# A change to a kernel

A Trainium2 kernel in raw Bass. Each change is traced through the code before it is run; then its result is given, and at the end why.

## The inputs

From the reference program:

~~~python
D_MODEL = 1024
BATCH = 1
SEQ = 512
DEPTH = 2
GRID_W = 64
MIX_WIDTH = 2 * D_MODEL
FOURIER_WIDTH = MIX_WIDTH // 2
N_FOURIER_GROUPS = 4
FOURIER_GROUP = FOURIER_WIDTH // N_FOURIER_GROUPS
ATTN_WIDTH = MIX_WIDTH - FOURIER_WIDTH
HEAD_DIM = 128
N_Q_HEADS = ATTN_WIDTH // HEAD_DIM
N_KV_HEADS = 2
Q_PER_KV = N_Q_HEADS // N_KV_HEADS
KV_WIDTH = N_KV_HEADS * HEAD_DIM
Q_BLOCK = 128
ROPE_THETA = 10000.0
ROPE_AXIS_DIM = HEAD_DIM // 2
RNN_WIDTH = MIX_WIDTH
N_RNN_BLOCKS = 16
RNN_BLOCK = RNN_WIDTH // N_RNN_BLOCKS
CONV_WIDTH = 4
CONV_LEFT = 2
RG_LRU_C = 8.0
NORM_EPS = 1e-6
EVEN_IN_WIDTH = 2 * FOURIER_WIDTH + ATTN_WIDTH + 2 * KV_WIDTH + ATTN_WIDTH
EVEN_SPLITS = (FOURIER_WIDTH,
               2 * FOURIER_WIDTH,
               2 * FOURIER_WIDTH + ATTN_WIDTH,
               2 * FOURIER_WIDTH + ATTN_WIDTH + KV_WIDTH,
               2 * FOURIER_WIDTH + ATTN_WIDTH + 2 * KV_WIDTH)
DEPTH_2 = 1
CHUNK = 64
EPS = 1e-6
GDN_HEADS = 8
GDN_DK = 128
def setup_inputs(seed=0):
    out = dict(first_inputs(seed))
    for name, value in second_inputs(seed + 1).items():
        if name != "x":
            out[name + "_2"] = value
    return out
def setup_inputs(seed=0):
    import zlib
    import numpy as np
    out = dict(_drawn_inputs(seed))
    spreads = {}
    factors = {'q_gain': 8.0,
     'k_gain': 4.675,
     'gate_a_b': 8.0,
     'gate_x_b': 5.785,
     'gdn_out_norm_w_2': 3.96,
     'hgrn_out_norm_w_2': 2.722,
     'norm_xattn_w_2': 5.196,
     'norm_mem_w_2': 5.15,
     'router_group_b_2': 64.0,
     'router_expert_b_2': 30.743,
     'final_norm_w_2': 7.628,
     'norm_ffn_w_2': 8.0}
    for name, (base, spread) in spreads.items():
        noise = np.random.default_rng([zlib.crc32(name.encode()), seed]).standard_normal(out[name].shape)
        drawn = base * np.exp(spread * noise) if base else spread * noise
        out[name] = jnp.asarray(drawn.astype(out[name].dtype))
    for name, factor in factors.items():
        out[name] = (out[name] * factor).astype(out[name].dtype)
    return out
~~~

## The kernel

This version passes the check below. Parts that the changes do not touch are left out, as marked.

~~~python
from contextlib import ExitStack
import numpy as np
import concourse.bass as bass
from concourse import mybir
F32 = mybir.dt.float32
F32R = mybir.dt.float32r
I32 = mybir.dt.int32
U32 = mybir.dt.uint32
ACT = mybir.ActivationFunctionType
ALU = mybir.AluOpType
AX = mybir.AxisListType
P = 128
SEQ = 512
NT = SEQ // P
D = 1024
KD = D // P
# ... lines 17 to 34 left out
NE = NG * EPG
FF = 512
BLK = 64
NRB = SEQ // BLK
OVER = 2 * SEQ // BLK - 1
BLOCKS = NE + OVER
RAW = 4
# ... lines 42 to 87 left out
def build(nc, io):
    ctx = ExitStack()
    sems = {}
    REUSED = {
# ... lines 92 to 148 left out
        "e_in4": ("x_in3", 80),
# ... lines 150 to 156 left out
        "hnT_dve": ("rg_prod", RB),
        "rt_pe": ("ab_done", 2),
        "hnT_pe": ("g_kvT", 2 * HEADS),
        "rt_taken": ("g_ready", 1),
        "rt_exp": ("l2_inv", 2),
        "y_zero": ("par_in", 16 * 11),
        "pair_T": ("y_odd", KD),
        "pair_turned": ("qkT_done", 3 * NT),
        "pair_S": ("qkT_act", 2 * NT),
        "pair_sum": ("rp_hi", RB // 4),
        "pair_added": ("rp_lo", RB // 4),
        "over_in": ("resid_back", 16),
        "over_added": ("g_M32", 2 * HEADS),
        "rt_act": ("ab_act", 2),
        "summed": ("g_kv", 2 * HEADS),
        "g_intra": ("rg_a", 2 * RB),
        "g_decT": ("conv2_base", 3 * HEADS),
        "g_DT": ("conv_base", RB),
        "cum_out": ("rg_sqrt", 2 * RB // BATCH),
        "cum_saved": ("x_in1", 16),
        "cum_back": ("x_in2", 16),
        "l2_saved": ("x_in3", 16),
        "l2_back": ("x_in0", 16),
    }
    def after(name, n):
        return sem(name), (REUSED[name][1] + n if name in REUSED else n)
    def sem(name):
        if name in REUSED:
            name = REUSED[name][0]
        if name not in sems:
            sems[name] = ctx.enter_context(nc.semaphore(name))
        return sems[name]
    BASE = 16512
    cursor = [BASE]
    def place(name, shape, dtype=F32):
        n = int(np.prod(shape[1:])) * 4
# ... lines 193 to 199 stand in the diff
        w_lo.append(place(f"w_lo{s}", [P, 4, 512], F32R))
    REG = 16384
    regions = cursor[0]
    cursor[0] += 8 * REG
    def view(name, region, shape, dtype=F32, at=0):
        return nc.alloc_sbuf_tensor_at(name, shape, dtype, offset=regions + region * REG + at)
    masks = place("masks", [P, 11, P])
    ident, m_le, m_gt, m_addT, m_addS = (masks[:, k] for k in range(5))
    m_level = [masks[:, 5, 0:HF], masks[:, 5, HF:], masks[:, 6, 0:HF]]
    ident_half = masks[:, 6, HF:]
    m_hgrn, m_before, ones, iota = (masks[:, k] for k in (7, 8, 9, 10))
    rope_at = cursor[0]
    rope = place("rope", [P, 2, NT, HD])
    par = place("par", [P, 104 + 128 + 96])
    PAR1, PAR2 = 104, 104 + 128
    small = place("small", [P, 784])
    mark_a = place("mark_a", [P, 8])
    mark_d = place("mark_d", [P, 2])
    tokid = place("tokid", [P, NT])
    zeros = place("zeros", [P, D // 4])
    assert cursor[0] <= 229344, cursor[0]
    psum = [ctx.enter_context(nc.psum_tensor(f"bank{b}", [P, 512], F32)) for b in range(8)]
    def dram(name, shape):
        return nc.dram_tensor(name, shape, F32, kind="Internal").ap()
    h_dram = dram("h_dram", [SEQ, D])
    hT_dram = nc.dram_tensor("hT_dram", [P, KD, SEQ], F32R, kind="Internal").ap()
    hn_dram = dram("hn_dram", [2 * SEQ + 1, D])
    r_dram = dram("r_dram", [SEQ, D])
    y_dram = dram("y_dram", [2 * SEQ + 1, D])
    y_over = dram("y_over", [2 * SEQ + 1, D])
    l2_dram = dram("l2_dram", [2, HEADS, SEQ])
    cum_dram = dram("cum_dram", [NT * HEADS, P])
    units, panels = [], []
    split_of = []
    def unit(src):
        u = dict(src=src, split=len(split_of), n=len(units))
        split_of.append(u["n"])
        units.append(u)
# ... lines 238 to 241 left out
    def panel(srcs, evac, nj=4):
# ... lines 243 to 246 left out
        p = dict(units=[u["split"] for u in us], evac=evac, nj=nj, done=done_total[0], at=evac_total[evac],
# ... lines 248 to 255 left out
    def two_panels(firsts, lasts, evac):
# ... lines 257 to 262 left out
        for x, (head, end) in enumerate(zip(us, ends)):
            order = [SIDE_BY_SIDE.index((x, j)) + 1 for j in range(NT)]
            panels.append(dict(units=[u["split"] for u in head + [end]], evac=evac, nj=4,
# ... lines 266 to 272 left out
    def wcol(w, c0, k0=0, rows=D):
        return [w[k:k + 512, c0:c0 + 512].rearrange("(k p) n -> p k n", p=P) for k in range(k0, k0 + rows, 512)]
# ... lines 275 to 284 left out
    pn["even_out"] = [panel(wcol(even_out, c, rows=2 * D), "D") for c in (0, 512)]
# ... lines 286 to 289 left out
    oo = [wcol(odd_out, c, rows=RNN) for c in (0, 512)]
    pn["odd_out"] = two_panels([oo[0][:3], oo[1][:3]], [oo[0][3], oo[1][3]], "D")
    TALL = pn["xr"][0]
    OUT0 = panels[pn["odd_out"][0]]["units"][0]
# ... lines 294 to 335 left out
    probs += [nc.alloc_sbuf_tensor_at(f"probs{2 + b}", [P, SEQ], F32, offset=rope_at + 2048 * b) for b in range(2)]
# ... lines 337 to 357 left out
    gs = [[view(f"gs{e}_{k}", r, [P, 2, P], at=at + 1024 * k) for k in range(8)] for e, (r, at) in enumerate(g_at)]
    nm16 = [view(f"nm16_{e}", r, [P, 2, 2, HF], at=at + 3072) for e, (r, at) in enumerate(g_at)]
    below = [view(f"below_{e}", r, [P, 2, 2, HF], at=at + 4096) for e, (r, at) in enumerate(g_at)]
    nm2 = [view(f"nm2_{e}", r, [P, 2, 2, HF], at=at + 5120) for e, (r, at) in enumerate(g_at)]
    g_R = [view(f"g_R_{e}", r, [P, 2, HF], at=at + 6144) for e, (r, at) in enumerate(g_at)]
    g_kS = [view(f"g_kS_{e}", r, [P, 2, P], at=at + 3072) for e, (r, at) in enumerate(g_at)]
    g_vB = [view(f"g_vB_{e}", r, [P, 2, P], at=at + 1024) for e, (r, at) in enumerate(g_at)]
# ... lines 365 to 386 left out
    xv = view("xv", 4, [P, MEM // P, D], at=8192)
    xpT = [view(f"xpT{b}", 7, [P, MEM // P, SEQ], at=4096 * b) for b in range(2)]
    xprobs = [view(f"xprobs{b}", 7, [P, MEM], at=8192 + 1024 * b) for b in range(4)]
    xo_hi, xo_lo = view("xo_hi", 5, [P, KD, SEQ], F32R), view("xo_lo", 6, [P, KD, SEQ], F32R)
    scan_mask = nc.alloc_sbuf_tensor_at("scan_mask", [P, SEQ], F32, offset=rope_at)
    out_norm = nc.alloc_sbuf_tensor_at("out_norm", [P, 2, HD], F32, offset=rope_at + 2048)
    gdn_par = nc.alloc_sbuf_tensor_at("gdn_par", [P, 2, HEADS], F32, offset=rope_at + 3072)
    hnT = view("hnT", 4, [P, KD, SEQ])
    ffn_gain = view("ffn_gain", 7, [P, D])
    w_router = view("w_router", 7, [P, KD, NG + NE], at=4096)
    b_router = view("b_router", 7, [P, NG + NE], at=8192)
    at6 = [0]
    def scratch(name, shape, dtype=F32):
        t = view(name, 6, shape, dtype, at=8192 + at6[0])
        at6[0] += (int(np.prod(shape[1:])) * 4 + 31) // 32 * 32
        assert at6[0] <= 8192
        return t
    logits = scratch("logits", [P, NT, NG + NE])
    hot_g = scratch("hot_g", [P, NT, NG])
    chosen = scratch("chosen", [P, NT, EPG])
    hot_e = scratch("hot_e", [P, 2, NT, EPG])
    experts = scratch("experts", [P, 2, NT, NE])
    both = scratch("both", [P, NT, NE])
    before = scratch("before", [P, NT + 1, NE])
    steps = scratch("steps", [P, 2, NRB - 1])
    pick = scratch("pick", [P, 2, NT * NE])
    iota_neg = scratch("iota_neg", [P, EPG])
    over_e = scratch("over_e", [P, OVER * NE])
    over_n = scratch("over_n", [P, OVER])
    per_e = [scratch(f"per_e{k}", [P, NE]) for k in range(4)]
    per_t = [scratch(f"per_t{k}", [P, 2 * NT]) for k in range(9)]
    weight = scratch("weight", [P, 2, NT])
    NOBODY = 4 * SEQ
    slot_id = scratch("slot_id", [P, 2 * NT])
    row_end = scratch("row_end", [P, 1])
    tok_of = scratch("tok_of", [BLK, BLOCKS + 1], I32)
# ... lines 423 to 429 stand in the diff
            m = (len(split_of) + k) % SPL
            e_hi.append(w_hi[m])
            e_lo.append(w_lo[m])
        else:
            r = (1, 3, 4, 7)[k - 2]
            e_hi.append(view(f"e_hi{k}", r, [P, 4, 512], F32R))
            e_lo.append(view(f"e_lo{k}", r, [P, 4, 512], F32R, at=8192))
    xg = view("xg", 5, [BLK, D])
    bT = view("bT", 5, [P, KD, 2, BLK], F32R, at=4096)
    g_rows, u_rows = (view(n, 5, [P, FF // P, P], at=at) for n, at in (("g_rows", 8192), ("u_rows", 10240)))
    fold = view("fold", 5, [P, BLK], at=12288)
    silu_g, act_h = view("silu_g", 5, [P, FF // P, BLK], at=12544), view("act_h", 5, [P, FF // P, BLK], at=13568)
    aT_hi, aT_lo = view("aT_hi", 6, [P, FF // P, BLK], F32R), view("aT_lo", 6, [P, FF // P, BLK], F32R, at=2048)
    y_rows = view("y_rows", 6, [BLK, D], at=4096)
    PAIR = NE - 2
    y_pair = view("y_pair", 5, [P, D], at=8192)
    pair_of = [scratch(f"pair_of{k}", [P, 2 * NT, 2]) for k in range(2)]
    pair_T, pair_S = (masks[:, k:k + 4].rearrange("p k n -> p (k n)") for k in (1, 5))
    pair_bank = ((0, 1), (2, 4), (5, 6), (3, 7))
    picked = [eraw[t][:].rearrange("p (a b) n -> p a (b n)", a=2) for t in range(NT)]
    last_gain = nc.alloc_sbuf_tensor_at("last_gain", [P, D], F32, offset=rope_at)
    G_EVEN, G_ODD, G_MIX, G_X, G_MEM, CONV_B, LB, LAM = 0, 8, 16, 24, 32, 40, 56, 72
    CONV_W, GATE_AB, GATE_XB, CONV2 = PAR1, PAR1 + 64, PAR1 + 96, PAR2
    SS, RS, DECAY, HALF, LBC, OML, ST, SUMS = 0, 4, 8, 40, 72, 80, 96, 136
    T0, T1, T2, T3 = 200, 232, 264, 296
    ABC, GG, BETA, NBETA, CUM, ECUM, EREST, SB, ELAST, PICK, DEC8 = 328, 392, 424, 456, 488, 520, 552, 584, 616, 648, 712
    qk_gain = small[:, ABC:ABC + 2 * HD].rearrange("p (k d) -> p k d", d=HD)
    def col(c, n=1):
        return small[:, c:c + n]
    def pcol(c, n=1):
        return par[:, c:c + n]
    def f32(ap):
        return ap.bitcast(F32)
    class Chain:
        def __init__(self, eng, name):
            self.eng, self.sem, self.n = eng, sem(name), 0
# ... lines 466 to 481 left out
    for k in range(RAW):
        slot = (len(units) + k) % RAW
        REUSED[f"e_in{k}"] = (f"raw_in{slot}", 16 * len(range(slot, len(units), RAW)))
    unit_free = {u["split"]: u["free"] for u in units}
    apart = {panels[pn["qkv2"][0]]["units"][0]: (view("w_hi_apart", 4, [P, 4, 512], F32R), view("w_lo_apart", 4, [P, 4, 512], F32R, at=8192))}
# ... lines 487 to 493 left out
    r = f = 0
    for name, tiles, features in (("even", NT, KD), ("odd", NT, KD), ("final", NT, 0), ("mix", NT, KD), ("mem", MEM // P, KD),
                                  ("x", NT, KD), ("ffn", NT, 0), ("last", NT, 0)):
        rows_at[name], feat_at[name] = r, f
        r, f = r + tiles, f + features
    def at_row(name, t):
        if name == "final":
            return rows_at["final"] + 2 * t + 1
        if name == "mix":
            return rows_at["final"] + 2 * t + 2
        return rows_at[name] + t + 1
    def norm_bank(name, f):
        base = 4 * (pn[{"even": "f_in", "odd": "xr", "mix": "qkv2", "mem": "xk", "x": "xq"}[name]][0] % 2)
        if name == "mem":
            return psum[base + f // 2][:, (f % 2) * MEM:(f % 2) * MEM + MEM]
        return psum[(base + f) % 8][:]
    def together(eng, k):
        eng.wait_ge(sem("act_stage"), k)
        eng.wait_ge(sem("dve_stage"), k)
    block = ctx.enter_context(nc.Block())
    @block.sync
    def _(sp):
        x_rows = io["x"][0].rearrange("(t p) d -> p t d", p=P)
        def x_tiles(ts):
            for t in ts:
                sp.dma_start(resid[:, t], x_rows[:, t]).then_inc(sem(f"x_in{t}"), 16)
        sp.dma_start(ident, io["c_masks"][0]).then_inc(sem("first_in"), 16)
        sp.dma_start(prow[G_EVEN:G_EVEN + KD, 0], io["even_norm"][0].rearrange("(r p) -> r p", p=P)).then_inc(sem("first_in"), 16)
        x_tiles((0, 1))
        for u in units:
            n, s = u["n"], u["n"] % RAW
            if n == 1:
                x_tiles((2, 3))
            if n >= RAW:
                sp.wait_ge(sem("lo_done"), units[n - RAW]["split"] + 1)
            dst = raw[s][:]
# ... lines 530 to 554 stand in the diff
        fetch(1, 1, DN)
        fetch(2, 2, GU)
        with sp.Fori(2, NE - 1) as e:
            fetch(e + 1, e + 1, GU)
            fetch(e, e, DN)
        fetch(NE - 1, NE - 1, DN)
        together(sp, 23)
        sp.wait_ge(sem("y_saved"), 16 * PAIR)
        sp.wait_ge(sem("gu_lo"), 4 * NE)
        for t in range(NT):
            sp.dma_start(picked[t], y_dram[0:2 * SEQ].rearrange("(a t p) d -> p t a d", p=P, t=NT)[:, t]).then_inc(sem(f"picked{t}"), 16)
        n_over = sp.value_load(over[0:1, OVER:OVER + 1], min_val=0, max_val=OVER)
        with sp.If(n_over > 0):
            sp.wait_ge(*after("pair_added", 2 * NT))
            with sp.Fori(NE, BLOCKS) as b:
                e = sp.value_load(over[0:1, bass.ds(b - NE, 1)], min_val=0, max_val=NE - 1)
                fetch(b, e, GU)
                fetch(b, e, DN, d_done=2)
            sp.wait_ge(sem("y_saved"), 16 * (BLOCKS - 2))
            for t in range(NT):
                sp.dma_start(picked[t], y_over[0:2 * SEQ].rearrange("(a t p) d -> p t a d", p=P, t=NT)[:, t]).then_inc(sem("over_in"), 16)
        out = io["out"][0].rearrange("(t p) d -> p t d", p=P)
        for t in range(NT):
            sp.wait_ge(sem("norm_rows"), at_row("last", t))
            sp.dma_start(out[:, t], resid[:, t]).then_inc(sem("out_saved"), 16)
        sp.wait_ge(*after("out_saved", 16 * NT))
    def raw_arrived(eng, n):
        eng.wait_ge(sem(f"raw_in{n % RAW}"), 16 * (n // RAW + 1))
    @block.gpsimd
    def _(pool):
        def load(dst, src, name):
            pool.dma_start(dst, src).then_inc(sem(name), 16)
        def rows(r, k, src):
            n = src.shape[0]
            load(prow[r:r + n, k], src, "par_in")
        def vec(a):
            return a.rearrange("(r p) -> r p", p=P)
        rows(G_ODD, 0, vec(io["odd_norm"][0]))
        rows(G_MIX, 0, vec(io["norm_mix_w_2"][0]))
        rows(G_X, 0, vec(io["norm_xattn_w_2"][0]))
        rows(G_MEM, 0, vec(io["norm_mem_w_2"][0]))
        rows(CONV_B, 0, vec(io["conv_b"][0]))
        rows(LB, 0, io["hgrn_lb_2"].rearrange("l (r p) -> (l r) p", p=P))
        rows(LAM, 0, io["rglru_lambda"][0].rearrange("l (r p) -> (l r) p", p=P))
        rows(0, 1, io["conv_w"][0].rearrange("l (r p) -> (l r) p", p=P))
        rows(64, 1, io["gate_a_b"][0].rearrange("l r p -> (l r) p"))
        rows(96, 1, io["gate_x_b"][0].rearrange("l r p -> (l r) p"))
        rows(0, 2, io["conv_w_2"][0].rearrange("l (r p) -> (l r) p", p=P))
# ... lines 603 to 626 left out
        def gate_weights(blk):
            for g, w in enumerate(("gate_a_w", "gate_x_w")):
# ... lines 629 to 704 left out
        pool.memset(xg[:], 0.0).then_inc(sem("xg_clear"), 1)
        def gather(b):
            if b:
                pool.wait_ge(sem("x_T"), b)
            pool.indirect_dma_start(out=xg[:], out_offset=None, in_=hn_dram,
                                    in_offset=bass.IndirectOffsetOnAxis(ap=tok_of[:, b:b + 1], axis=0),
                                    bounds_check=2 * SEQ, oob_is_err=False).then_inc(sem("x_rows"), 16)
        def scatter(b):
            pool.wait_ge(sem("y_out"), 2 * b + 2)
            pool.indirect_dma_start(out=y_dram if b < NE else y_over, out_offset=bass.IndirectOffsetOnAxis(ap=tok_of[:, b:b + 1], axis=0),
# ... lines 715 to 732 left out
    def _(pe):
# ... lines 734 to 738 left out
        def gemm_unit(p, ui, act_in, feature, ntok=SEQ, js=None):
            pan = panels[p]
            m = pan["units"][ui]
            last_unit = ui == len(pan["units"]) - 1
            if js is None:
                js = range(pan["nj"])
            if 0 in js:
                pe.wait_ge(sem("lo_done"), m + 1)
            wh, wl = split_to(m)
            for j in js:
                for k in range(4):
# ... lines 750 to 759 left out
                    for x, (st, mv) in enumerate(pairs):
# ... lines 761 to 763 left out
            if not last_unit and pan["nj"] - 1 in js:
# ... lines 765 to 769 left out
        def gemm(ps, act_in, feature, ntok=SEQ):
            for p in ps:
                banks_free(p)
                for ui in range(len(panels[p]["units"])):
                    gemm_unit(p, ui, act_in, feature, ntok)
        def turn(name, t, fs):
            pe.wait_ge(sem("norm_rows"), at_row(name, t))
            for f in fs:
                tr = pe.transpose(norm_bank(name, f)[:, t * P:t * P + P], normed[name][:, t, f * P:f * P + P], ident)
                if t == NT - 1:
                    tr.then_inc(sem("norm_T"), 1)
        def norm(name, after_panels=None):
# ... lines 782 to 785 left out
            for half, p in enumerate(after_panels):
# ... lines 787 to 802 left out
        pe.transpose(psum[0][:, 0:KD], prow[0:KD, 0], ident[0:KD, 0:KD]).then_inc(sem("par_T"), 1)
# ... lines 804 to 809 left out
        def channels(g):
# ... lines 811 to 815 left out
            for x, part in enumerate((RE, RE, IM, IM)):
# ... lines 817 to 830 left out
        for k, n in enumerate((104, 128, 96)):
            pe.transpose(psum[5 + k][:, 0:n], prow[0:n, k], ident[0:n, 0:n]).then_inc(sem("par_T"), 1)
# ... lines 833 to 868 left out
        for t in range(NT):
            pe.wait_ge(sem("rope_done"), t + 1)
            for hg in range(3):
# ... lines 872 to 877 left out
                for h in range(4 * hg, min(4 * hg + 4, NQ + NKV)):
                    src = q_tok[:, t, h * HD:h * HD + HD] if h < NQ else kv_tok[:, t, (h - NQ) * HD:(h - NQ + 1) * HD]
                    tr = pe.transpose(qkT_bank(i)[:, (h % 4) * P:(h % 4) * P + P], src, ident)
# ... lines 881 to 911 left out
        for i in range(n_i):
# ... lines 913 to 919 left out
            for k in range(NT):
                tr = pe.transpose(psum[i % 2][:, k * P:k * P + P], probs[i % 4][:, k * P:k * P + P], ident)
            tr.then_inc(sem("at_tr"), 1)
            for j in {n_i - 3: (0, 1), n_i - 2: (2,), n_i - 1: (3,)}.get(i, ()):
                pe.wait_ge(sem("at_exp"), n_i - 3 + j)
                gemm_unit(pn["even_out"][0], 0, mix, False, js=(j,))
# ... lines 926 to 935 left out
        def tall(p, act_in):
            old = panels[p - 2]
            pe.wait_ge(sem("evac_act" if old["evac"] == "A" else "evac_dve"), old["at"] + old["nj"])
            m = panels[p]["units"][0]
            pe.wait_ge(sem("lo_done"), m + 1)
            wh, wl = split_to(m)
            for j in range(2):
                for k in range(KD):
# ... lines 944 to 946 left out
                    for x, (st, mv) in enumerate(((st_h, ah), (st_l, ah), (st_h, al))):
# ... lines 948 to 966 left out
        def rnn_unit(o, u, js=range(NT)):
# ... lines 968 to 974 left out
            m = pan["units"][u]
            pe.wait_ge(sem("rp_lo"), u + 1)
            pe.wait_ge(sem("lo_done"), m + 1)
            wh, wl = split_to(m)
            for j in js:
                c = slice(j * P, j * P + P)
                for k in range(4):
                    ah, al = rp_hi[:, 4 * u + k, c], rp_lo[:, 4 * u + k, c]
                    for x, (st, mv) in enumerate(((ah, wh[:, k]), (ah, wl[:, k]), (al, wh[:, k]))):
# ... lines 984 to 1005 left out
        def decays():
            pe.wait_ge(sem("ab_lo"), 1)
            for k in range(KD):
                ah, al = hT(k)
                for x, (st, mv) in enumerate(((wab_hi[:, k], ah), (wab_lo[:, k], ah), (wab_hi[:, k], al))):
                    mm = pe.matmul(psum[0][0:2 * HEADS], st, mv, start=k == 0 and x == 0, stop=k == KD - 1 and x == 2)
            mm.then_inc(sem("ab_done"), 1)
        def decays_T():
            pe.wait_ge(sem("ab_act"), 1)
            for t in range(NT):
                tr = pe.transpose(psum[1][:, t * 16:t * 16 + 16], ab_rows[:, t * P:t * P + P], ident[0:16, 0:16])
# ... lines 1017 to 1032 left out
        def two(e, b, at, f, inc=None):
# ... lines 1034 to 1037 left out
        def blocks(e, b, at, f, inc=None):
# ... lines 1039 to 1043 left out
        def two_T(e, b, at, f, inc=None):
            for c in range(2):
                mm = pe.transpose(bank(e, b)[:, at + c * P:at + c * P + P], f(c), ident)
# ... lines 1047 to 1061 left out
        def others(n, es):
            for e in es:
                pe.wait_ge(sem("g_M"), 2 * (n + e) + 2)
                blocks(e, 0, 0, lambda c, r: (gs[e][2][r, c, r], ident[r, r]), "g_NT")
# ... lines 1066 to 1072 left out
        for n, p in enumerate(pn["qkv2"]):
# ... lines 1074 to 1101 left out
        for n in range(0, 2 * HEADS, 4):
# ... lines 1103 to 1127 left out
            for lv in range(2):
                for e in EE:
                    pe.wait_ge(sem(("g_R8", "g_J0")[lv]), n + e + 1)
                    pe.wait_ge(sem(("g_M32", "g_M64")[lv]), n + e + 1)
                    blocks(e, 0, 0, lambda c, r: (g_R[e][r, c], ident[r, r]))
# ... lines 1133 to 1138 left out
            for e in EE:
                pe.wait_ge(sem("g_J1"), n + e + 1)
                for c in range(2):
                    pe.matmul(bank(e, 0)[UP, c * HF:c * HF + HF], g_R[e][UP, c], ident[UP, UP], start=True, stop=True)
# ... lines 1143 to 1188 left out
        def branch(b, w_panels):
# ... lines 1190 to 1192 left out
            for half in range(2):
                last = panels[(pn["og_" + b] + gate)[1 + half]]
                pe.wait_ge(sem("evac_act"), last["at"] + last["nj"])
                for t in range(NT):
                    pe.wait_ge(sem("y_rows"), t + 1 + (NT if b == "b" else 0))
                    for f in range(4):
                        c = (4 * half + f) * P
                        tr = pe.transpose(psum[4 * (gate[1 - half] % 2) + f][:, t * P:t * P + P], o[:, t, c:c + P], ident)
# ... lines 1201 to 1216 left out
        for h in range(HEADS):
            pe.wait_ge(*after("h_kd", h + 1))
            for t in range(NT):
                tr = pe.transpose(psum[h][:, t * P:t * P + P], forget[:, h, t * P:t * P + P], ident)
# ... lines 1221 to 1244 left out
        def from_states(t):
            for h in range(HEADS):
# ... lines 1247 to 1250 left out
                for s, r in enumerate(HALVES):
# ... lines 1252 to 1255 left out
        def from_chunks(t):
            for h in range(HEADS):
                bk, cs = out_bank(t, h)
                for s, r in enumerate(HALVES):
# ... lines 1260 to 1286 left out
        for t in range(MEM // P):
            pe.wait_ge(sem("norm_rows"), at_row("mem", t))
            for f in range(KD):
                tr = pe.transpose(norm_bank("mem", f)[:, t * P:t * P + P], mem_xs[:, t, f * P:f * P + P], ident)
# ... lines 1291 to 1337 left out
        for i in range(n_x):
# ... lines 1339 to 1346 left out
            for m in range(MEM // P):
                tr = pe.transpose(psum[i % 2][:, m * P:m * P + P], xprobs[i % 4][:, m * P:m * P + P], ident)
            tr.then_inc(sem("xa_tr"), 1)
            if i % NT == 1 and i >= NT:
                xattend(i // NT - 1)
            for j in {n_x - 3: (0, 1), n_x - 2: (2,), n_x - 1: (3,)}.get(i, ()):
                pe.wait_ge(*after("xa_exp", n_x - 3 + j))
                gemm_unit(pn["xo"][0], 0, attended, False, js=(j,))
        xattend(XH - 1)
        stage(wait=False)
        gemm_unit(pn["xo"][0], 1, attended, False)
        gemm(pn["xo"][1:2], attended, False)
        stage(wait=False)
        first = 4 * (pn["xo"][0] % 2)
        def turn_ffn(t, fs):
            pe.wait_ge(sem("norm_rows"), at_row("ffn", t))
            for f in fs:
                tr = pe.transpose(psum[(first + f) % 8][:, t * P:t * P + P], xs[:, t, f * P:f * P + P], ident)
                if t == NT - 1:
                    tr.then_inc(sem("hnT_pe"), 1)
        for half, p in enumerate(pn["xo"]):
            pe.wait_ge(sem("evac_dve"), panels[p]["at"] + panels[p]["nj"])
            for t in range(NT - 1):
                turn_ffn(t, range(4 * half, 4 * half + 4))
        turn_ffn(NT - 1, range(KD))
        pe.wait_ge(*after("router_in", 16 * 5))
        R = NG + NE
        for k in range(KD):
            pe.wait_ge(*after(("hnT_act", "hnT_dve")[k % 2], k // 2 + 1))
            for t in range(NT):
                mm = pe.matmul(psum[first][:, t * R:t * R + R], hnT[:, k, t * P:t * P + P], w_router[:, k], start=k + t == 0, stop=k + t == KD + NT - 2)
        mm.then_inc(sem("rt_pe"), 1)
        pe.wait_ge(*after("rt_taken", 1))
        pe.matmul(psum[1][:, 0:(NT + 1) * NE], ones, before[:].rearrange("p t e -> p (t e)"), start=True, stop=False)
        pe.matmul(psum[1][:, 0:NT * NE], m_before, both[:].rearrange("p t e -> p (t e)"), start=False, stop=True).then_inc(sem("rt_pe"), 1)
        pe.wait_ge(*after("rt_taken", 2))
        for n in range(2 * NT):
            mm = pe.matmul(psum[3][0:BLK, 0:BLOCKS + 1], hot_r[:, n], hot_b[:, n], start=n == 0, stop=n == 2 * NT - 1)
        mm.then_inc(sem("rt_pe"), 1)
# ... lines 1386 to 1392 stand in the diff
            pe.wait_ge(sem("x_rows"), 16 * b + 16)
        def gate_up(b, first=False, rows_next=True):
            if not first:
                pe.wait_ge(sem("gu_out"), 2 * b)
            for u in range(4):
                if u == 0:
                    pe.wait_ge(sem("x_lo"), b + 1)
                pe.wait_ge(sem("gu_lo"), 4 * b + u + 1)
                for k in range(4):
                    if rows_next and u == 3 and k == 2:
                        rows_there(b + 1)
                    f = 4 * (u % 2) + k
                    rows = bT[:, f].rearrange("p s r -> p (s r)")
                    pe.matmul(psum[u // 2][:], rows, e_hi[u][:, k], start=f == 0, stop=False)
                    mm = pe.matmul(psum[u // 2][:], rows, e_lo[u][:, k], start=False, stop=f == KD - 1)
                mm.then_inc(sem("gu_used"), 1)
        def acts_T(b, first=False):
            pe.wait_ge(sem("gu_out"), 2 * b + 2)
            if not first:
                pe.wait_ge(sem("e_prod"), b)
            for g, rows in enumerate((g_rows, u_rows)):
                for k in range(FF // P):
                    c = (g * (FF // P) + k) * BLK
                    tr = pe.matmul(psum[4][:, c:c + BLK], rows[:, k], fold[:], start=True, stop=True)
            tr.then_inc(sem("h_T"), 1)
        def down_unit(b, u, done=0):
            hi, lo = e_hi[4 + u], e_lo[4 + u]
            pe.wait_ge(sem("d_lo"), 2 * b + (u + 1 - 2 * done))
            for k in (2 * u, 2 * u + 1):
                for half in range(2):
                    out, w = psum[5 + half][0:BLK], 2 * (k % 2) + half
                    pe.matmul(out, aT_hi[:, k], hi[:, w], start=k == 0, stop=False)
                    pe.matmul(out, aT_hi[:, k], lo[:, w], start=False, stop=False)
                    mm = pe.matmul(out, aT_lo[:, k], hi[:, w], start=False, stop=k == 3)
            mm.then_inc(sem("d_used"), 1)
        def down(b, us=range(2), first=False, done=0):
            if 0 in us:
                pe.wait_ge(sem("h_lo"), b + (1 - done))
                if not first:
                    pe.wait_ge(sem("y_out"), 2 * b)
            for u in us:
                down_unit(b, u, done)
        def last_down():
# ... lines 1436 to 1442 stand in the diff
                    if u == 1:
                        mm.then_inc(sem("d_used"), 1)
        def pair_sums():
            pe.wait_ge(sem("gu_out"), 2 * NE)
            for t in range(NT):
                for half in range(2):
                    pe.wait_ge(sem("y_out"), 2 * NE - 1 + (half if t < NT - 1 else 1))
                    pe.matmul(psum[pair_bank[t][half]][:], pair_S[:, t * P:t * P + P], y_pair[:, 512 * half:512 * half + 512],
                              start=True, stop=True).then_inc(sem("pair_sum"), 1)
        rows_there(0)
        rows_T(0)
        gate_up(0, True)
        rows_T(1)
        pe.wait_ge(*after("pair_T", 1))
        for t in range(NT):
            tr = pe.transpose(psum[7][:, t * P:t * P + P], pair_T[:, t * P:t * P + P], ident)
        tr.then_inc(sem("pair_turned"), 1)
        acts_T(0, True)
        gate_up(1)
        rows_T(2)
        down(0, first=True)
        acts_T(1)
        with pe.Fori(2, NE - 1) as e:
            gate_up(e)
            rows_T(e + 1)
            down(e - 1)
            acts_T(e)
        gate_up(NE - 1, rows_next=False)
        down(NE - 2, (0,))
        acts_T(NE - 1)
        down(NE - 2, (1,))
        last_down()
        pair_sums()
        n_over = pe.value_load(over[0:1, OVER:OVER + 1], min_val=0, max_val=OVER)
        with pe.If(n_over > 0):
            pe.wait_ge(*after("pair_added", 2 * NT))
# ... lines 1479 to 1485 stand in the diff
                down(b, done=1)
    @block.scalar
    def _(act):
        stage_n = [0]
        next_hi = [0]
        def stage(wait=True):
            stage_n[0] += 1
            act.activation(mark_a[0:1, 0:1], mark_a[0:1, 1:2], ACT.Copy).then_inc(sem("act_stage"), 1)
            if wait:
                together(act, stage_n[0])
        def hi_to(m_end):
            while next_hi[0] < min(m_end, len(split_of)):
                m = next_hi[0]
                n = split_of[m]
                raw_arrived(act, n)
                if m >= SPL and m not in apart:
                    act.wait_ge(sem(unit_free[m - SPL][0]), unit_free[m - SPL][1])
                act.activation(split_to(m)[0][:], raw[n % RAW][:], ACT.Copy).then_inc(sem("hi_done"), 1)
                next_hi[0] += 1
        def gemm(ps, evac, ahead=SPL):
            for x, p in enumerate(ps):
                m0 = panels[p]["units"][0]
                hi_to(m0 + 2)
                if x and evac:
                    read(ps[x - 1], x - 1, evac)
                hi_to(m0 + len(panels[p]["units"]))
            if ahead:
                hi_to(next_hi[0] + 1)
            if evac:
                read(ps[-1], len(ps) - 1, evac)
            hi_to(panels[ps[-1]]["units"][-1] + 1 + ahead)
        def read(p, x, evac):
            for j in range(panels[p]["nj"]):
                act.wait_ge(sem("panel_done"), panels[p]["done_at"][j])
                ins = evac(x, j, psum[4 * (p % 2) + j])
                if panels[p]["evac"] == "A":
                    ins.then_inc(sem("evac_act"), 1)
        def to(dst, func=ACT.Copy, **kw):
# ... lines 1524 to 1553 left out
        for k, (r, n, c) in enumerate(((KD, 104 - KD, KD), (0, 128, PAR1), (0, 96, PAR2))):
# ... lines 1555 to 1636 left out
        def sigmoids(blk):
            if blk >= BATCH:
                act.wait_ge(sem("rg_prod"), blk - BATCH + 1)
            for d in range(2):
                it = 2 * blk + d
                for g, dst in enumerate((rr, ri)):
# ... lines 1643 to 1665 left out
        first = panels[TALL]["units"][0]
# ... lines 1667 to 1748 left out
        def gbank(e, b, at=0, n=256):
            return psum[2 * e + b][:, at:at + n].rearrange("p (c j) -> p c j", j=P)
        def halves(e, b, at=0, n=P, r=slice(0, P)):
# ... lines 1752 to 1766 left out
        m = panels[pn["qkv2"][0]]["units"][0]
# ... lines 1768 to 1928 left out
        gemm(pn["xk"], lambda x, j, bank: act.activation(xkT[:, 4 * x + j], bank[:, 0:MEM], ACT.Copy))
        gemm(pn["xv"], to(lambda x, j: xv[:, j, x * 512:x * 512 + 512]))
        norm_T("x", G_X, hT_hi)
        gemm(pn["xq"][0:1], to(lambda x, j: xqT[:, j]))
        act.activation(mark_a[0:1, 3:4], mark_a[0:1, 1:2], ACT.Exp)
        n_x = XH * NT
        def xevac(i):
            h, t = i // NT, i % NT
            act.wait_ge(*after("xa_tr", i + 1))
            if h >= 2:
                act.wait_ge(*after("xa_av", 2 * (h - 2) + 2))
            act.activation(xpT[h % 2][:, :, t * P:t * P + P], psum[i % 2][:, 0:MEM].rearrange("p (k s) -> p k s", s=P),
                           ACT.Copy).then_inc(sem("xa_pT"), 1)
        def xhead_hi(h):
            for c in range(2):
                act.wait_ge(*after("xa_av", 2 * h + c + 1))
                act.activation(xo_hi[:, 2 * h + c], psum[2 + c][:], ACT.Copy).then_inc(sem("xa_hi"), 1)
        for i in range(n_x):
            act.wait_ge(*after("xa_max", i + 1))
            if i >= 4:
                act.wait_ge(*after("xa_tr", i - 3))
            act.activation(xprobs[i % 4][:], psum[4 + i % 4][:, 0:MEM], ACT.Exp, bias=col(T0 + i), scale=XD ** -0.5,
                           accum_out=col(SUMS + i)).then_inc(sem("xa_exp"), 1)
            if i == 2:
                read(pn["xq"][1], 1, to(lambda x, j: xqT[:, 4 + j]))
                stage(wait=False)
            if i >= 2:
                xevac(i - 2)
            if i % NT == 3 and i >= NT:
                xhead_hi(i // NT - 1)
            if i in (4, 8):
                hi_to(next_hi[0] + 1)
        xevac(n_x - 2)
        xevac(n_x - 1)
        xhead_hi(XH - 1)
        stage()
# ... lines 1965 to 1971 stand in the diff
        stage(wait=False)
        norm_rows("ffn", resid, added=pn["xo"][-1])
        for f in range(0, KD, 2):
            act.wait_ge(*after("hnT_pe", f + 1))
            act.activation(hnT[:, f], psum[(4 * (pn["xo"][0] % 2) + f) % 8][:], ACT.Copy).then_inc(sem("hnT_act"), 1)
        gu_hi(0, range(3), True)
        act.wait_ge(*after("rt_exp", 1))
        act.activation(logits[:, :, 0:NG], logits[:, :, 0:NG], ACT.Exp).then_inc(sem("rt_act"), 1)
# ... lines 1980 to 1986 stand in the diff
        act.wait_ge(*after("rt_pe", 1))
        d_hi(0, 0, True)
        d_hi(0, 1, True)
        act.wait_ge(sem("hn_saved"), 16 * 3)
        gu_hi(0, (3,), True)
        stage()
        def gu_out(b, g, first=False):
            act.wait_ge(sem("gu_used"), 4 * b + 2 * g + 2)
            if not first:
                act.wait_ge(sem("h_T"), b)
            act.activation((g_rows, u_rows)[g][:], psum[g][:].rearrange("r (p k) -> r k p", k=FF // P),
                           ACT.Copy).then_inc(sem("gu_out"), 1)
        def silu_of_gate(b, first=False):
            act.wait_ge(sem("h_T"), b + 1)
            if not first:
                act.wait_ge(sem("e_prod"), b)
            act.activation(silu_g[:], psum[4][:, 0:256].rearrange("p (k r) -> p k r", r=BLK), ACT.Silu).then_inc(sem("e_silu"), 1)
        def x_hi(b, first=False):
            act.wait_ge(sem("x_T"), b + 1)
            if not first:
                act.wait_ge(sem("gu_used"), 4 * b)
            act.activation(bT[:, :, 0], psum[2][:].rearrange("p (k r) -> p k r", r=BLK), ACT.Copy).then_inc(sem("x_hi"), 1)
        def h_hi(b, first=False):
            act.wait_ge(sem("e_prod"), b + 1)
            if not first:
                act.wait_ge(sem("d_used"), 2 * b)
            act.activation(aT_hi[:], act_h[:], ACT.Copy).then_inc(sem("h_hi"), 1)
        def y_half(b, u, first=False, done=0):
            act.wait_ge(sem("d_used"), 2 * b + 2)
            if not first:
                act.wait_ge(sem("y_saved"), 16 * (b - done))
            act.activation(y_rows[:, 512 * u:512 * u + 512], psum[5 + u][0:BLK], ACT.Copy).then_inc(sem("y_out"), 1)
        def step(e, y=True, first=False, ahead=True, last_first=False):
            if ahead:
                gu_hi(e + 1, (0,))
            gu_out(e, 0, first)
# ... lines 2023 to 2074 left out
    def _(dve):
# ... lines 2076 to 2083 left out
        def lo_to(m_end):
            while next_lo[0] < min(m_end, len(split_of)):
                m = next_lo[0]
                dve.wait_ge(sem("hi_done"), m + 1)
                dve.tensor_tensor(split_to(m)[1][:], raw[split_of[m] % RAW][:], f32(split_to(m)[0][:]),
                                  ALU.subtract).then_inc(sem("lo_done"), 1)
                next_lo[0] += 1
        def gemm(ps, evac, ahead=SPL, before_last=None, read_last=True):
            for x, p in enumerate(ps):
                m0 = panels[p]["units"][0]
# ... lines 2094 to 2096 left out
                lo_to(m0 + len(panels[p]["units"]))
# ... lines 2098 to 2103 left out
            lo_to(panels[ps[-1]]["units"][-1] + 1 + ahead)
# ... lines 2105 to 2118 left out
        def scale(name, src, t, rows=None, gain=None):
            out = rows if rows is not None else (mem_xs if name == "mem" else normed[name])
# ... lines 2121 to 2127 left out
        def norm_rows(name, src, tiles=range(NT), add=None, **kw):
            for x, t in enumerate(tiles):
# ... lines 2130 to 2323 left out
        first = panels[TALL]["units"][0]
# ... lines 2325 to 2456 left out
        def gbank(e, b, at=0):
# ... lines 2458 to 2460 left out
        def halves(e, b, at=0, r=slice(0, P)):
# ... lines 2462 to 2492 left out
        m = panels[pn["qkv2"][0]]["units"][0]
# ... lines 2494 to 2565 left out
        for t in range(NT):
# ... lines 2567 to 2576 left out
            if t < NT - 1:
# ... lines 2578 to 2581 left out
                for hg in range(2):
                    hs = slice(4 * hg, 4 * hg + 4)
                    dve.wait_ge(*after("s_ds", 2 * t + hg + 1))
                    ds = psum[4 + hg][:].rearrange("p (h d) -> p h d", d=P)
                    if t:
                        dve.tensor_tensor(s_out[:, hs], ds, s_out[:, hs], ALU.add).then_inc(sem("s_new"), 1)
                    else:
                        dve.tensor_copy(s_out[:, hs], ds).then_inc(sem("s_new"), 1)
# ... lines 2590 to 2735 left out
        def gu_lo(b, us):
            for u in us:
                dve.wait_ge(sem("gu_hi"), 4 * b + u + 1)
                dve.tensor_tensor(e_lo[u][:], eraw[u][:], f32(e_hi[u][:]), ALU.subtract).then_inc(sem("gu_lo"), 1)
# ... lines 2740 to 2746 left out
        for a in range(2):
            own(dve.tensor_scalar(slot_id[:, a * NT:a * NT + NT], tokid[:], float(a * SEQ - NOBODY), None, ALU.add))
            own(dve.tensor_scalar(steps[:, a], iota[:, 1:NRB], float(BLK), 0.5 - a, ALU.mult, ALU.add))
        own(dve.tensor_scalar(row_end[:], ident[:, BLK - 1:BLK], float(2 * SEQ - NOBODY), float(NOBODY), ALU.mult, ALU.add))
        own(dve.memset(before[:, 0], 0.0))
        own(dve.tensor_tensor(fold[:], ident[:, 0:BLK], ident[:, BLK:P], ALU.add))
        own.wait()
        gu_lo(0, range(3))
# ... lines 2755 to 2789 left out
        pos, _, first, further, r = per_t[0:5]
# ... lines 2791 to 2819 left out
        own(dve.scalar_tensor_tensor(r[:], further[:], float(-BLK), pos[:], ALU.mult, ALU.add))
# ... lines 2821 to 2824 left out
        for hot, ids, n in ((hot_r, r, BLK), (hot_b, first, BLOCKS + 1)):
# ... lines 2826 to 2836 left out
        own.link(dve.tensor_scalar(tok_of[:], psum[3][0:BLK, 0:BLOCKS + 1], float(NOBODY), row_end[0:BLK], ALU.add, ALU.min))
        stage()
        def d_lo(b, us, done=0):
            for u in us:
                dve.wait_ge(sem("d_hi"), 2 * b + (u + 1 - done))
                dve.tensor_tensor(e_lo[4 + u][:], eraw[4 + u][:], f32(e_hi[4 + u][:]), ALU.subtract).then_inc(sem("d_lo"), 1)
        def product(b, first=False, done=0):
# ... lines 2844 to 2846 left out
            dve.tensor_tensor(act_h[:], psum[4][:, 256:512].rearrange("p (k r) -> p k r", r=BLK), silu_g[:],
                              ALU.mult).then_inc(sem("e_prod"), 1)
        def x_lo(b):
            dve.wait_ge(sem("x_hi"), b + 1)
            dve.tensor_tensor(bT[:, :, 1], psum[2][:].rearrange("p (k r) -> p k r", r=BLK), f32(bT[:, :, 0]),
# ... lines 2852 to 2855 left out
        gu_lo(0, (3,))
        d_lo(0, range(2))
# ... lines 2858 to 2861 left out
        wide = [P, NT, 2, BLK]
        for a, half in enumerate((pair_T, pair_S)):
# ... lines 2864 to 2868 left out
        gu_lo(1, (0, 1, 2))
        x_lo(1)
        gu_lo(1, (3,))
# ... lines 2872 to 2876 left out
        with dve.Fori(1, NE - 1) as e:
            gu_lo(e + 1, (0, 1, 2))
            x_lo(e + 1)
            gu_lo(e + 1, (3,))
            d_lo(e, (0,))
            product(e)
            d_lo(e, (1,))
# ... lines 2884 to 2898 left out
        with dve.If(n_over > 0):
            with dve.Fori(NE, BLOCKS) as b:
                gu_lo(b, range(4))
                x_lo(b)
                product(b, done=1)
                d_lo(b, range(2), done=2)
# ... lines 2905 to 2914 left out
        for t in range(NT):
            scale("last", resid, t, rows=resid, gain=last_gain)
    ctx.close()
INPUTS = ["x", "even_norm", "even_w_in", "fourier_w", "q_gain", "k_gain", "even_w_out", "odd_norm", "odd_w_in",
# ... lines 2919 to 2922 left out
          "router_group_b_2", "router_expert_w_2", "router_expert_b_2", "expert_w_gate_2", "expert_w_up_2",
          "expert_w_down_2", "final_norm_w_2"]
# ... lines 2925 to 2930 left out
    io = {name: nc.dram_tensor(name, a.shape, mybir.dt.from_np(a.dtype), kind="ExternalInput").ap()
          for name, a in arrays.items()}
# ... lines 2933 to 2936 left out
~~~

## The check

Each version is built for the chip and then run in the instruction-level simulator with its race detector on. The run must end, and the outputs must be finite and agree with the reference within bounds. A version can fail by a data race, a semaphore race, a deadlock, NaN or inf, wrong values, a read of memory that it has not written, or a refusal by the build. The simulator fills memory that was never written with NaN and refuses most reads of bytes that still belong to an earlier tile.

## Change 1, to the kernel above

~~~diff
--- before.py
+++ after.py
@@ -193,7 +193,8 @@
         t = nc.alloc_sbuf_tensor_at(name, shape, dtype, offset=cursor[0])
         cursor[0] += (n + 31) // 32 * 32
         return t
-    raw = [place(f"raw{s}", [P, 4, 512]) for s in range(RAW)]
+    raws = place("raws", [P, 4 * RAW, 512])
+    raw = [raws[:, 4 * s:4 * s + 4] for s in range(RAW)]
     w_hi, w_lo = [], []
     for s in range(SPL):
         w_hi.append(place(f"w_hi{s}", [P, 4, 512], F32R))
@@ -423,7 +424,9 @@
     over = scratch("over", [P, OVER + 1], I32)
     hot_r = view("hot_r", 5, [P, 2 * NT, BLK], at=8192)
     hot_b = view("hot_b", 5, [P, 2 * NT, BLOCKS + 1], at=4096)
-    eraw = [raw[(len(units) + k) % RAW] for k in range(4)] + [view(f"eraw{k}", 2, [P, 4, 512], at=8192 * k) for k in range(2)]
+    assert len(units) % RAW in (0, 2)
+    whole = [raws[:, 4 * s:4 * s + KD] for s in ((len(units) + k) % RAW for k in (0, 2))] + [view("eraw_dn", 2, [P, KD, 512])[:]]
+    eraw = [w[:, 4 * u:4 * u + 4] for w in whole for u in range(2)]
     e_hi, e_lo = [], []
     for k in range(6):
         if k < 2:
@@ -530,25 +533,24 @@
             if u["src"].shape[1] == KD:
                 dst = dst.rearrange("p k (h n) -> p (k h) n", h=2)
             sp.dma_start(dst, u["src"]).then_inc(sem(f"raw_in{s}"), 16)
-        def expert(e, k):
-            if k < 4:
-                w = io["expert_w_gate_2" if k < 2 else "expert_w_up_2"][0]
-                return w[bass.ds(e, 1)].rearrange("a (h p k) n -> p (a h) k n", p=P, k=4)[:, k % 2]
-            w = io["expert_w_down_2"][0]
-            return w[bass.ds(e, 1)].rearrange("a (p k) (h n) -> p (a k h) n", p=P, h=2)[:, 4 * (k - 4):4 * (k - 4) + 4]
-        def fetch(b, e, ks, first=False, d_done=0):
-            for k in ks:
+        def expert(e, j):
+            w = io[("expert_w_gate_2", "expert_w_up_2", "expert_w_down_2")[j]][0][bass.ds(e, 1)]
+            if j < 2:
+                return w.rearrange("a (p k) n -> p (a k) n", p=P)
+            return w.rearrange("a (p k) (h n) -> p (a k h) n", p=P, h=2)
+        def fetch(b, e, js, first=False, d_done=0):
+            for j in js:
                 if not first:
-                    if k < 4:
-                        sp.wait_ge(sem("gu_lo"), 4 * b + (k - 3))
+                    if j < 2:
+                        sp.wait_ge(sem("gu_lo"), 4 * b + (2 * j - 2))
                     else:
-                        sp.wait_ge(sem("d_lo"), 2 * b + (k - 5 - d_done))
-                sp.dma_start(eraw[k][:], expert(e, k)).then_inc(sem(f"e_in{k}"), 16)
-        GU, DN = range(4), (4, 5)
-        for k in GU:
-            u = units[len(units) - RAW + k]
-            sp.wait_ge(sem("lo_done"), u["split"] + 1)
-            fetch(0, 0, [k], True)
+                        sp.wait_ge(sem("d_lo"), 2 * b - d_done if d_done else 2 * b)
+                sp.dma_start(whole[j][:], expert(e, j)).then_inc(sem(f"e_in{2 * j}"), 16)
+        GU, DN = (0, 1), (2,)
+        for j in GU:
+            for u in units[len(units) - RAW + 2 * j:len(units) - RAW + 2 * j + 2]:
+                sp.wait_ge(sem("lo_done"), u["split"] + 1)
+            fetch(0, 0, [j], True)
         together(sp, 20)
         fetch(0, 0, DN, True)
         fetch(1, 1, GU)
@@ -1386,7 +1388,7 @@
         stage()
         def rows_T(b):
             for f in range(KD):
-                rows = xg[:, 512 * (f // 4) + f % 4:512 * (f // 4) + 512:4]
+                rows = xg[:, f:D:KD]
                 tr = pe.transpose(psum[2][:, f * BLK:f * BLK + BLK], rows, ident[0:BLK, 0:BLK])
             tr.then_inc(sem("x_T"), 1)
         def rows_there(b):
@@ -1436,7 +1438,7 @@
             pe.wait_ge(*after("pair_S", 1))
             pe.wait_ge(sem("e_prod"), NE)
             for u in range(2):
-                pe.wait_ge(*after(f"e_in{4 + u}", 16 * NE))
+                pe.wait_ge(*after("e_in4", 16 * NE))
                 for half in range(2):
                     for k in (2 * u, 2 * u + 1):
                         mm = pe.matmul(psum[(3, 7)[half]][LOW], act_h[:, k], eraw[4 + u][:, 2 * (k % 2) + half], start=k == 0, stop=k == 3)
@@ -1479,7 +1481,7 @@
             with pe.Fori(NE, BLOCKS) as b:
                 pe.wait_ge(sem("x_lo"), b)
                 rows_there(b)
-                pe.matmul(psum[2][:, 0:BLK], xg[:, 0:512:4], ident[0:BLK, 0:BLK], start=True, stop=True)
+                pe.matmul(psum[2][:, 0:BLK], xg[:, 0:D:KD], ident[0:BLK, 0:BLK], start=True, stop=True)
                 rows_T(b)
                 gate_up(b, rows_next=False)
                 acts_T(b)
@@ -1965,7 +1967,7 @@
         gemm(pn["xo"], None)
         def gu_hi(b, us, first=False):
             for u in us:
-                act.wait_ge(*after(f"e_in{u}", 16 * b + 16))
+                act.wait_ge(*after(f"e_in{2 * (u // 2)}", 16 * b + 16))
                 if not first:
                     act.wait_ge(sem("gu_used"), 4 * b + (u - 3))
                 act.activation(e_hi[u][:], eraw[u][:], ACT.Copy).then_inc(sem("gu_hi"), 1)
@@ -1980,7 +1982,7 @@
         act.wait_ge(*after("rt_exp", 2))
         act.activation(weight[:, 1], weight[:, 1], ACT.Exp).then_inc(sem("rt_act"), 1)
         def d_hi(b, u, first=False):
-            act.wait_ge(*after(f"e_in{4 + u}", 16 * b + 16))
+            act.wait_ge(*after("e_in4", 16 * b + 16))
             if not first:
                 act.wait_ge(sem("d_used"), 2 * b + (u - 1))
             act.activation(e_hi[4 + u][:], eraw[4 + u][:], ACT.Copy).then_inc(sem("d_hi"), 1)
~~~

### Trace

1. The hunks in order.
- H1: four tensors `raw{s}` become one `raws` [128, 16, 512]; `raw[s]` are slices.
- H2: new assert; `whole[0..1]` are 8-row slices of `raws`, `whole[2]` is `eraw_dn` in region 2; `eraw[0..5]` are halves of these.
- H3: `expert` and `fetch` issue three DMAs a block in place of six, on `e_in0`, `e_in2`, `e_in4`; new `gu_lo`, `d_lo`, `lo_done` waits; gate/up rows are laid out `(p k)` with k = 8.
- H4: `rows_T` reads `xg[:, f:D:KD]`.
- H5: `last_down` waits on `e_in4` for both u.
- H6: the overflow loop's matmul reads `xg[:, 0:D:KD]`.
- H7, H8: `gu_hi` waits on `e_in0`/`e_in2`, `d_hi` on `e_in4`.

2. Space and names. `raws` takes 16·512·4 = 32768 B, equal to 4·8192, so every later offset stays. `eraw_dn` takes 8·512·4 = 16384 B = REG, the bytes of the two old views. It is written by `fetch(0, 0, DN, True)` after `together(sp, 20)` and read only through `eraw[4]`, `eraw[5]` behind `e_in4`. `raw[s][:]` is now a slice of an access pattern; its rearrange `p k (h n) -> p (k h) n` needs k step 512 = 2·256, which holds.

3. Slots and the assert. Let L = `len(units)`. The lines that count the units are left out, so L % 4 cannot be formed from the printed code; an odd L would stop the build at the assert. For L % 4 = 0: s = 0, 2, rows 0:8 and 8:16. For L % 4 = 2: s = 2, 0, rows 8:16 and 0:8. In both, `eraw[k]` is raw slot (L + k) % 4, as before.

4. First fetch. Is a slot overwritten while a unit is still split? For j = 0 the waits cover `units[L-4]` and `units[L-3]`, slots L % 4 and (L+1) % 4, exactly `whole[0]`. For j = 1 they cover `units[L-2]`, `units[L-1]`. `lo_done >= split + 1` follows the DVE read of raw, and `lo_to` waits `hi_done >= m + 1` first, so the ACT read is finished as well.

5. Base values. `REUSED["e_in0"]` is `raw_in{L%4}` with base 16 times the units of that slot; `e_in2` likewise. One DMA of +16 per block lands on each, as before, so `16 * b + 16` over the base still marks block b. `e_in4` is `x_in3` from 80, again one increment a block. `e_in1`, `e_in3`, `e_in5` receive nothing now. The printed waiters were all moved by H5, H7 and H8; `raw_arrived` waits only up to the bases.

6. Gate/up refill. `gu_lo` reaches 4b + u + 1 after the DVE read of `eraw[u]` in block b. Fetch of block b waits 4b − 2 for j = 0 and 4b for j = 1. b = 1: 2 means u = 0, 1 of block 0; 4 means u = 2, 3. b = 2: 6 and 8. b = NE − 1: 4NE − 6 and 4NE − 4, the same members of block NE − 2. Each `gu_lo` waits `gu_hi >= 4b + u + 1`, so the ACT copies are covered. Could two DMAs be in flight on `e_in0`? The Trainium skill, DMA: Bandwidth & Descriptors, warns that two transfers in flight on one semaphore can fill each other's count. DMA b is issued only after `gu_lo >= 4b - 2`, behind ACT's wait for all of DMA b − 1, so one is in flight at a time.

7. Down refill. Main loop: `d_lo >= 2b`; b = 1 gives 2, both halves of block 0; b = NE − 1 gives 2NE − 2, both halves of block NE − 2. Overflow, `d_done=2`: the wait is 2b − 2. The old waits were 2b − 3 (k = 4) and 2b − 2 (k = 5), so the new one is the larger. At b = NE it is 2NE − 2. The last main block is read raw by `last_down`; PE then runs `pair_sums`, and SP waits `pair_added` 2·NT before the overflow loop. The line incrementing `pair_added` is left out. At b = NE + 1 the wait is 2NE: `down_unit(b, u, done=1)` waits 2b + u − 1, so block NE's two `d_lo` bring the count to 2NE − 1 and 2NE, which agrees. With b a loop register, the expression is `2 * b - 2` or `2 * b`, chosen in Python.

8. Cycles. SP now asks earlier for more. `fetch(1, 1, GU)` waits `gu_lo >= 2`, then 4; the old sequence waited 1, 2, 3, 4 in the same place, so SP's final wait per group is unchanged. What changes is that `eraw[0]` of block b arrives only after u = 1 of b − 1, and `eraw[2]` after u = 3 of b − 1. On ACT, `gu_hi(b, u)` runs in rising order, so `gu_hi(b-1, 1)` and `gu_hi(b-1, 3)` precede `gu_hi(b, 0)`. On DVE `gu_lo(e+1, (0,1,2))` follows `gu_lo(e, (3,))`. SP order in the loop: GU(e+1) needs `gu_lo >= 4e+4`, DN(e) needs `d_lo >= 2e`. `d_lo(e-1, (1,))` sits on DVE before `gu_lo(e+1, ...)`, and needs `d_hi(e-1, 1)`, which needs DN(e−1), issued earlier, and `d_used >= 2(e-1)`. A cycle would need ACT to place `d_hi(e, 0)` before `d_hi(e-1, 1)`; the counting wait `d_hi >= 2b + u + 1` counts on the other order. Block 0: `gu_hi(0, range(3))` needs both first DMAs, which wait only on `lo_done`.

9. Contraction order. Old: `eraw[u][:, k]`, partition p, held weight row 512·(u%2) + 4p + k, and `rows_T` took columns 512·(f//4) + f%4 + 4p. New: `(p k)` with 1024 rows gives k = 8, so `whole[j][p, f]` is row 8p + f, and `eraw[u][:, k]` is f = 4·(u%2) + k, the f of `gate_up`. `xg[:, f:D:KD]` has 128 columns f + 8p: f = 0 gives 0..1016, f = 7 gives 7..1023. After the transpose partition p of `bT[:, f]` holds feature 8p + f, matching. Shapes: source [128, 8, 512] against `whole[j]` [128, 8, 512].

10. Down weights. The rearrange is the old one without its slice: index 2k + h, [128, 8, 512]; `eraw[4+u]` is entries 4u..4u+3, the old slice. Each partition's source run is 8·512 contiguous elements, and the SBUF side is contiguous too. Both sides are fp32, so SP needs no cast.

11. H6. `xg[:, 0:D:KD]` is [64, 128] as stationary operand, output [128, 64] in `psum[2][:, 0:BLK]`, the shape of the old operand. It follows `rows_there(b)`, and `rows_T(b)` overwrites those columns next on PE with f = 0. The step is along the partition only.

12. `picked[t]` rearranges `eraw[t]` as `p (a b) n -> p a (b n)`; b step 512 merges with n. Its DMAs wait `gu_lo >= 4 * NE`, after the last reads. In the overflow loop `fetch(NE, e, GU)` overwrites `whole[0..1]` only after `pair_added`, and the second `picked` fill waits `y_saved`, unchanged.

13. Weighing. No fault follows from the printed lines. The open points are the assert on L, which cannot be counted, and any waiter on `e_in5` in omitted lines. The riskiest new access is the 16 KiB write into `whole[j]` over two halves still being read; `sp.wait_ge(sem("gu_lo"), 4 * b + (2 * j - 2))` closes it, and `d_lo >= 2b` does so for `whole[2]`. The version should pass.

Verdict before the run: it passes the check (chance of passing: 85 in 100).

### Result

The version passed the check. It also gave the right result on a Trainium2 chip.

## Why change 1 passed

A near version read memory that it had not written, or went out of bounds:

~~~text
RuntimeError: Attempt to read data for sbuf tensor raw2_51 (id: 8) accessed memory that's potentially conflicting with
  - whole0_264 (line 429, 
~~~

From that version to this one:

~~~diff
--- before.py
+++ after.py
@@ -194,5 +194,6 @@
         cursor[0] += (n + 31) // 32 * 32
         return t
-    raw = [place(f"raw{s}", [P, 4, 512]) for s in range(RAW)]
+    raws = place("raws", [P, 4 * RAW, 512])
+    raw = [raws[:, 4 * s:4 * s + 4] for s in range(RAW)]
     w_hi, w_lo = [], []
     for s in range(SPL):
@@ -424,8 +425,7 @@
     hot_r = view("hot_r", 5, [P, 2 * NT, BLK], at=8192)
     hot_b = view("hot_b", 5, [P, 2 * NT, BLOCKS + 1], at=4096)
-    eraw = [raw[(len(units) + k) % RAW] for k in range(4)] + [view(f"eraw{k}", 2, [P, 4, 512], at=8192 * k) for k in range(2)]
     assert len(units) % RAW in (0, 2)
-    whole_at = [BASE + 8192 * ((len(units) + k) % RAW) for k in (0, 2)] + [regions + 2 * REG]
-    whole = [nc.alloc_sbuf_tensor_at(f"whole{j}", [P, KD, 512], F32, offset=at) for j, at in enumerate(whole_at)]
+    whole = [raws[:, 4 * s:4 * s + KD] for s in ((len(units) + k) % RAW for k in (0, 2))] + [view("eraw_dn", 2, [P, KD, 512])[:]]
+    eraw = [w[:, 4 * u:4 * u + 4] for w in whole for u in range(2)]
     e_hi, e_lo = [], []
     for k in range(6):
~~~

The easiest place to break is the name under which the expert weights are written and read. The near version allocated separate tensors `whole{j}` at `BASE + 8192 * ((len(units) + k) % RAW)` as DMA targets, while `eraw` still named `raw[(len(units) + k) % RAW]`. The rule comes from the check: the simulator refuses most reads of bytes that belong to another tile.

The message names `raw2_51` against `whole0_264`. So `whole0` covered slot 2, which means `len(units) % RAW` is 2 and `whole0` spanned 16384 B, slots 2 and 3. The refused read is likely `gu_hi`'s copy of `eraw[0]`, then `raw2`, after the first fetch.

This version keeps one tensor, `raws = place("raws", [P, 4 * RAW, 512])`, and cuts the readers from the writers: `eraw = [w[:, 4 * u:4 * u + 4] for w in whole for u in range(2)]`. The DMA and its readers share `raws`, or `eraw_dn` for the down weights. Before the change the DMA wrote `eraw[k][:]` itself.

In time, the refill of two halves is held by `sp.wait_ge(sem("gu_lo"), 4 * b + (2 * j - 2))` and by `d_lo >= 2 * b`.

The near version addressed the same bytes, so a chip would likely not notice the names; not run.

The trace in hindsight. The forecast was right. Steps 2 to 4 decided it: `eraw[k]` are slices of `whole`, written before they are read, and steps 6 and 7 closed the refills. The trace did not state that a second tensor over the same bytes would be refused, and step 13 ranked the refill wait as the riskiest access instead. Step 3 left `len(units) % RAW` open: the build passed the assert, and the message points to 2. The pass settles the doubt about a waiter on `e_in5` for the paths that the run took. Steps 5 and 7 rested on left-out lines (other waiters, the `pair_added` increment), step 8 on the unprinted rest of ACT's `step`.

To carry over. When several SBUF buffers are merged into one DMA target in raw Bass, check that the write and every later read go through slices of one tensor, not through separate allocations at the same offset. Check also that the refill waits for the last reader of every merged part.
